# A change to a kernel

A Trainium2 kernel in raw Bass for eight cores. Each change is traced through the code before it is run; then its result is given, and at the end why.

## The inputs

From the reference program:

~~~python
D_MODEL = 2048
BATCH = 1
SEQ = 256
DEPTH = 1
HEAD_DIM = 128
MIX_WIDTH = D_MODEL
DIFF_WIDTH = MIX_WIDTH // 4
DIL_WIDTH = MIX_WIDTH - DIFF_WIDTH
N_DIL_HEADS = DIL_WIDTH // HEAD_DIM
DIL_CONFIGS = ((128, 1), (512, 4), (2048, 16))
DIL_BLOCK = 64
DIFF_QK_DIM = 64
DIFF_V_DIM = 2 * DIFF_QK_DIM
N_DIFF_HEADS = DIFF_WIDTH // DIFF_V_DIM
DIFF_QK_WIDTH = N_DIFF_HEADS * 2 * DIFF_QK_DIM
IN_WIDTH = 3 * DIL_WIDTH + 2 * DIFF_QK_WIDTH + DIFF_WIDTH
Q_BLOCK = 128
ROPE_THETA = 500000.0
ROPE_FRACTION = 4
PEER_HEADS = 8
PEER_N_KEYS = 128
PEER_N_EXPERTS = PEER_N_KEYS * PEER_N_KEYS
PEER_KEY_DIM = 256
PEER_TOPK = 16
PEER_TOKEN_BLOCK = 64
LN_EPS = 1e-5
NEG_BIG = -1e30
DEEPNORM_ALPHA = (2.0 * DEPTH) ** 0.25
DEEPNORM_BETA = (8.0 * DEPTH) ** -0.25
kernel_name = "hybrid_dilated_diffattn_peer_encoder_layer"
_drawn_inputs = setup_inputs
def setup_inputs(seed: int = 0) -> dict:
    key = jax.random.key(seed)
    ks = jax.random.split(key, 20)
    f32 = jnp.float32
    def nrm(k, shape, scale):
        return jax.random.normal(k, shape, f32) * scale
    col_scale = jnp.concatenate([
        jnp.ones((2 * DIL_WIDTH,), f32), jnp.full((DIL_WIDTH,), DEEPNORM_BETA, f32),
        jnp.ones((2 * DIFF_QK_WIDTH,), f32), jnp.full((DIFF_WIDTH,), DEEPNORM_BETA, f32)])
    return {
        "x": nrm(ks[0], (BATCH, SEQ, D_MODEL), 1.0),
        "ln_emb_g": 1.0 + nrm(ks[1], (D_MODEL,), 0.02),
        "ln_emb_b": nrm(ks[2], (D_MODEL,), 0.02),
        "w_in": nrm(ks[3], (DEPTH, D_MODEL, IN_WIDTH), D_MODEL ** -0.5) * col_scale,
        "dil_norm_g": 1.0 + nrm(ks[4], (DEPTH, HEAD_DIM), 0.02),
        "lambda_q1": nrm(ks[5], (DEPTH, DIFF_QK_DIM), 0.1),
        "lambda_k1": nrm(ks[6], (DEPTH, DIFF_QK_DIM), 0.1),
        "lambda_q2": nrm(ks[7], (DEPTH, DIFF_QK_DIM), 0.1),
        "lambda_k2": nrm(ks[8], (DEPTH, DIFF_QK_DIM), 0.1),
        "subln_g": 1.0 + nrm(ks[9], (DEPTH, DIFF_V_DIM), 0.02),
        "w_out": nrm(ks[10], (DEPTH, MIX_WIDTH, D_MODEL), MIX_WIDTH ** -0.5 * DEEPNORM_BETA),
        "ln1_g": 1.0 + nrm(ks[11], (DEPTH, D_MODEL), 0.02),
        "ln1_b": nrm(ks[12], (DEPTH, D_MODEL), 0.02),
        "peer_w_query": nrm(ks[13], (DEPTH, D_MODEL, PEER_HEADS * PEER_KEY_DIM), D_MODEL ** -0.5),
        "peer_sub_keys": nrm(ks[14], (DEPTH, PEER_HEADS, 2, PEER_N_KEYS, PEER_KEY_DIM // 2), (PEER_KEY_DIM // 2) ** -0.5),
        "peer_u": nrm(ks[15], (DEPTH, PEER_N_EXPERTS, D_MODEL), D_MODEL ** -0.5),
        "peer_v": nrm(ks[16], (DEPTH, PEER_N_EXPERTS, D_MODEL), DEEPNORM_BETA),
        "ln2_g": 1.0 + nrm(ks[17], (DEPTH, D_MODEL), 0.02),
        "ln2_b": nrm(ks[18], (DEPTH, D_MODEL), 0.02),
    }
def setup_inputs(seed=0):
    import zlib
    import numpy as np
    out = dict(_drawn_inputs(seed))
    spreads = {}
    factors = {'lambda_q1': 8.0, 'subln_g': 3.18, 'ln2_g': 2.822, 'ln2_b': 2.841}
    for name, (base, spread) in spreads.items():
        noise = np.random.default_rng([zlib.crc32(name.encode()), seed]).standard_normal(out[name].shape)
        drawn = base * np.exp(spread * noise) if base else spread * noise
        out[name] = __import__('jax').numpy.asarray(drawn.astype(out[name].dtype))
    for name, factor in factors.items():
        out[name] = (out[name] * factor).astype(out[name].dtype)
    return out
~~~

## The kernel

This version passes the check below. Parts that the changes do not touch are left out, as marked.

~~~python
import math
import numpy as np
import concourse.bass as bass
# ... lines 4 to 10 stand in the diff
CORES = 8
P = 128
D = 2048
S = 256
OWN = S // CORES
T = S // P
KT = D // P
N = P // OWN
W = D // N
PER = W // P
DH = 128
DIL_HEADS = 12
DIFF_HEADS = 4
HEADS = DIL_HEADS + DIFF_HEADS
GROUPS = HEADS // N
DIFF_DQ = 64
ROPE_THETA = 500000.0
HALF_DIL = DH // 4 // 2
HALF_DIFF = DIFF_DQ // 4 // 2
ROPE_W = 2 * HALF_DIL + 2 * HALF_DIFF
ROT = 2 * HALF_DIL
# ... lines 32 to 44 left out
assert MAP_ROT == 2 * HALF_DIFF and HEADS_ROT == P and DIFF_HEADS == N and GROUPS == PER
TILES = KT
ROT_TILES = D * HEADS * ROT // (P * D)
QUERY_TILES = TILES // GROUPS
# ... lines 49 to 52 left out
BATCHES = GROUPS + 1
Q0 = ROT_TILES
FRONT = ROT_TILES + QUERY_TILES
# ... lines 56 to 65 stand in the diff
C_ROPE = C_MASK + S
C_ROPEQ = C_ROPE + T * ROPE_W
C_IOTA = C_ROPEQ + ROPE_W
C_CHUNK = C_IOTA + TOPK
C_CHUNKT = C_CHUNK + N
C_END = C_CHUNKT + P
def row_group(n, block):
    return block + (block >= n)
def rot_tile(i):
    return 2 * i
def tile_of(n, r):
    return n - (n > r)
def core_order(core):
    return (np.arange(S) + OWN * core) % S
def shape_constants(core):
    c = np.zeros((P, C_END), np.float32)
    part = np.arange(P)
    pos = core_order(core)
    c[:, C_ID:C_ID + P] = np.eye(P, dtype=np.float32)
    c[:, C_SAME:C_SAME + P] = part[:, None] % OWN == part[None, :] % OWN
    q, k = pos[:OWN, None], pos[None, :]
    count = np.zeros((OWN, S), np.int64)
# ... lines 88 to 91 left out
    c[:, C_MASK:C_MASK + S] = np.tile(log_count, (N, 1))
# ... lines 93 to 98 left out
    rope = np.concatenate(rope, axis=1).astype(np.float32)
    c[:, C_ROPE:C_ROPEQ] = rope.reshape(T, P, ROPE_W).transpose(1, 0, 2).reshape(P, T * ROPE_W)
# ... lines 101 to 107 stand in the diff
        self.eng, self.sem, self.n = eng, sem, 0
    def step(self, ins):
# ... lines 110 to 112 left out
    def done(self, ins):
        self.eng.wait_ge(self.sem, self.step(ins))
def encoder_layer(nc, x, emb_gb, constants, w_k_rot, w_k, w_q, w_v, w_out, w_query, head_gain, lambdas, ln_gains,
                  keys_t, peer_u, peer_v, out):
    KB = 1024
    at = [16512]
    def take(name, shape, dt=F32):
        size = 4 * int(np.prod(shape[1:]))
        t = nc.alloc_sbuf_tensor_at(name, shape, dt, offset=at[0])
        at[0] += size + -size % 32
        return t
    def over(name, shape, offset, dt=F32):
        return nc.alloc_sbuf_tensor_at(name, shape, dt, offset=offset)
    cst = take("cst", [P, C_END])
    gain_h = take("gain_h", [P, 2, DH])
    lams = take("lams", [P, 8])
    q_rest = take("q_rest", [P, 2, DH])
    q_turned = take("q_turned", [P, ROT])
    q_rot = take("q_rot", [P, 2, N, ROT])
    qT_rest = take("qT_rest", [P, BATCHES, P])
    qT_rot = take("qT_rot", [P, BATCHES, P])
    mhalf = take("mhalf", [P, 4])
    meanvar = take("meanvar", [P, T, 2])
    rstd = take("rstd", [P, T, 2])
# ... lines 137 to 139 left out
    neg_max = take("neg_max", [P, BATCHES])
    den = take("den", [P, BATCHES])
    rden = take("rden", [P, BATCHES])
    sumsq = take("sumsq", [P, PER])
    rms = take("rms", [P, 2, PER])
# ... lines 145 to 164 stand in the diff
    mixT = over("mixT", [P, PER, P], SMALL + 4 * KB)
    h1 = over("h1", [P, W], SMALL + 6 * KB)
    h1T = over("h1T", [P, PER, P], SMALL + 8 * KB)
    query = over("query", [P, PER, P], SMALL)
    queryT = over("queryT", [P, PER, P], SMALL + 2 * KB)
    key_s = over("key_s", [P, UNITS, 2, N_KEYS], SMALL + 4 * KB)
# ... lines 171 to 188 stand in the diff
    top_i = take("top_i", [P, UNITS, 2, TOPK], U32)
    top_if = take("top_if", [P, UNITS, 2, TOPK])
# ... lines 191 to 205 left out
    wide_spread = take("wide_spread", [P, N, 6])
    wide_stats = take("wide_stats", [P, 6])
# ... lines 208 to 214 stand in the diff
    rows = [over(f"rows{i}", [P, D], HT + i * 4 * D if i < FREE_SLOTS else
                 RING + (LAST_TILES + i - FREE_SLOTS) % SLOTS * 4 * D) for i in range(ROW_SLOTS)]
# ... lines 217 to 225 stand in the diff
    const_in, gain_h_in, lam_in, gain_rows_in, keys_in = (sem(n) for n in (
        "const_in", "gain_h_in", "lam_in", "gain_rows_in", "keys_in"))
    w_in = [sem(f"w_in{s}") for s in range(SLOTS)]
    w_used = sem("w_used")
# ... lines 230 to 247 stand in the diff
        "squares", "eps", "root", "normed", "turned", "copied"))
    gain_spread, gain_out = sem("gain_spread"), sem("gain_out")
    residual = sem("residual")
    wide_st, wide_sum, wide_var, wide_root = (sem("wide_" + n) for n in ("stats", "sums", "var", "root"))
    h1_done, h1_turned, h1_copied = sem("h1_done"), sem("h1_turned"), sem("h1_copied")
    e_out, e_turned, e_copied, ks_done, ks_out = (sem("query_" + n) for n in (
        "out", "turned", "copied", "scored", "scores_out"))
# ... lines 255 to 259 left out
    def load(eng, tile):
        if tile < FRONT:
            i, j = divmod(tile, 2)
# ... lines 263 to 269 left out
        return eng.dma_start(slot(tile)[:], source).then_inc(w_in[tile % SLOTS], 16)
    def slot(tile):
        return ring[tile % SLOTS]
    def wait_tile(eng, tile):
        eng.wait_ge(w_in[tile % SLOTS], 16 * (tile // SLOTS + 1))
    def wait_used(eng, tile):
        i, j = divmod(tile, 2)
        if tile < FRONT and j == 0:
            eng.wait_ge(k_used, (i + 1) * (KT // ROT_TILES))
        elif tile < FRONT:
            eng.wait_ge(w_used, i + 1)
        else:
            eng.wait_ge(w_used, tile - ROT_TILES + 1)
# ... lines 283 to 291 stand in the diff
    GAIN_AFTER = {0: 2, 2: 3}
    H_BANKS = (6, 7)
# ... lines 294 to 298 left out
    P_BANKS = (0, 1)
    def turn_bank(j):
        return bank[H_BANKS[j % 2]][:]
    def query_tile(g, kt):
        return rot_tile(kt // KTS) + 1 if g == 0 else Q0 + g * GROUP + kt // KTS
# ... lines 304 to 307 left out
    def wait_weighted(eng, b):
        if b == 0:
            eng.wait_ge(qw_done, 1)
        else:
            wait_used(eng, key_tile(b, KEY_TILES - 1))
# ... lines 313 to 316 left out
    def batches_of(g):
        return slice(0, 2) if g == 0 else slice(g + 1, g + 2)
    def query_bank(g):
        return bank[Q_BANKS[0 if g == 0 else 1]]
# ... lines 321 to 326 left out
    def score_bank(b):
        return bank[Q_BANKS[1] if b == BATCHES - 1 else SCORE_BANK][:, 0:S]
    def qwT(b):
# ... lines 330 to 341 stand in the diff
    X_BANKS = (0, 2, 4, 6)
    QUERY_BANK, QUERY_T_BANK, KEY_S_BANK = (3, 4), (5, 6), (7, 1)
    DIL_SCALE, DIFF_SCALE = DH ** -0.5, DIFF_DQ ** -0.5
    def token_rows(n):
        return slice(n * OWN, (n + 1) * OWN)
    with nc.Block() as block:
        @block.sync
        def _(sp):
            x_v = x.rearrange("(t p) d -> p t d", p=P)
            for t in range(T):
                sp.dma_start(h[:, t, :], x_v[:, t, :]).then_inc(x_in[t], 16)
            for tile in range(ALL_TILES):
                if tile >= SLOTS:
                    wait_used(sp, tile - SLOTS)
                load(sp, tile)
                if tile == O0 - 1 + SLOTS:
# ... lines 358 to 362 left out
        def _(pool):
# ... lines 364 to 367 left out
            nc.gpsimd.tensor_tensor(rstd[:, :, 1], rstd[:, :, 0], mhalf[:, 0:T], ALU.pow).then_inc(emb_root, 1)
# ... lines 369 to 371 left out
            nc.gpsimd.tensor_tensor(rms[:, 1, :], rms[:, 0, :], mhalf[:, 0:PER], ALU.pow).then_inc(o_root, 1)
            pool.wait_ge(wide_var, 1)
            nc.gpsimd.tensor_tensor(rstd[:, 0, 1:2], rstd[:, 0, 0:1], mhalf[:, 0:1], ALU.pow).then_inc(wide_root, 1)
            for g in range(2 * PICKS):
# ... lines 376 to 379 left out
                if FREE_SLOTS <= g < ROW_SLOTS:
                    wait_used(pool, LAST_TILES + g - FREE_SLOTS)
# ... lines 382 to 389 left out
        def _(act):
            for i, row in enumerate(emb_rows):
                act.dma_start(row[:], emb_gb[:, i]).then_inc(emb_in[i], 16)
            act.dma_start(cst[:], constants).then_inc(const_in, 16)
            act.dma_start(gain_h[:], head_gain).then_inc(gain_h_in, 16)
            act.dma_start(lamv[:], lambdas.partition_broadcast(P)).then_inc(lam_in, 16)
# ... lines 396 to 420 stand in the diff
                if g == 0:
                    for to, first, last in ((q_rest[r, 0, 0:80], 0, 80), (q_rest[r, 1, 80:DH], 80, DH)):
                        nc.scalar.activation(to, queries_of[r, first:last], ACT.Copy, scale=DIFF_SCALE).then_inc(q_out_act, 1)
                else:
                    nc.scalar.activation(q_rest[r, 0, :], queries_of[r, 0:DH], ACT.Copy, scale=DIL_SCALE
                                         ).then_inc(q_out_act, 1)
                for n in (0, 1):
                    nc.scalar.copy(q_turned[token_rows(n), :], queries_of[token_rows(n), n * ROT:(n + 1) * ROT]
                                   ).then_inc(q_out_act, 1)
            def queries_copied(g):
                act.wait_ge(q_rest_turned, g + 1)
                nc.scalar.copy(qT_rest[:, batches_of(g), :], rest_turn_bank(g).rearrange("p (b q) -> p b q", q=P)
                               ).then_inc(q_rest_copied, 1)
            def rotated_queries_copied(g):
                act.wait_ge(q_rot_turned, g + 1)
                nc.scalar.copy(qT_rot[:, batches_of(g), :], rot_turn_bank(g).rearrange("p (b q) -> p b q", q=P)
                               ).then_inc(q_rot_copied, 1)
            def qw_out(b):
                wait_weighted(act, b)
# ... lines 440 to 450 stand in the diff
                                     accum_out=den[:, b:b + 1]).then_inc(exped, 1)
            act.wait_ge(map_zeros, 2)
            queries_out(0)
            wait_used(act, rot_tile(ROT_TILES - 1))
            nc.scalar.copy(k_rows[:, 0, :], bank[K_BANKS[0]][:]).then_inc(k_out_act, 1)
# ... lines 456 to 508 stand in the diff
                                     ).then_inc(o_squares, 1)
            act.wait_ge(o_turned, 1)
            nc.scalar.copy(mixT[:], bank[0][:].rearrange("p (i q) -> p i q", i=PER)).then_inc(o_copied, 1)
            for j in range(4):
                act.wait_ge(gain_spread, j + 1)
                nc.scalar.copy(gains[:, j, :], bank[2 + j][:]).then_inc(gain_out, 1)
            act.wait_ge(h1_turned, 1)
            nc.scalar.copy(h1T[:], bank[2][:].rearrange("p (i q) -> p i q", i=PER)).then_inc(h1_copied, 1)
            for u in range(UNITS):
                wait_used(act, E0 + (u + 1) * KT // UNITS - 1)
                nc.scalar.copy(query[:, 2 * u:2 * u + 2, :], bank[QUERY_BANK[u]][:, 0:2 * P].rearrange(
                    "p (c e) -> p c e", c=2)).then_inc(e_out, 1)
                act.wait_ge(e_turned, u + 1)
                nc.scalar.copy(queryT[:, 2 * u:2 * u + 2, :], bank[QUERY_T_BANK[u]][:, 0:2 * P].rearrange(
                    "p (c q) -> p c q", c=2)).then_inc(e_copied, 1)
                act.wait_ge(ks_done, u + 1)
                nc.scalar.copy(key_s[:, u, :, :], bank[KEY_S_BANK[u]][:, 0:2 * N_KEYS].rearrange(
                    "p (c n) -> p c n", c=2)).then_inc(ks_out, 1)
                if u == 0:
                    for n, b in enumerate(X_BANKS):
                        act.wait_ge(x_spread, n + 1)
                        nc.scalar.copy(x_rep[:, n * W:(n + 1) * W], bank[b][:]).then_inc(x_out, 1)
# ... lines 531 to 543 left out
        def _(dve):
# ... lines 545 to 554 left out
            def norm_pair(j):
                c = slice(j * 2 * P, (j + 1) * 2 * P)
                q, in_bank = j // 2, slice(j % 2 * 2 * P, (j % 2 + 1) * 2 * P)
                dve.wait_ge(emb_g_spread, q + 1)
                for t in range(T):
                    n = step_of(nc.vector.scalar_tensor_tensor(h[:, t, c], h[:, t, c], meanvar[:, t, 0:1],
                                                               bank[G_BANKS[q]][:, in_bank], ALU.subtract, ALU.mult))
                dve.wait_ge(chain.sem, n)
                dve.wait_ge(emb_b_out, q + 1)
                if j == 0:
                    dve.wait_ge(emb_root, 1)
                for t in range(T):
                    nc.vector.scalar_tensor_tensor(h[:, t, c], h[:, t, c], rstd[:, t, 1:2], emb_b[:, c],
                                                   ALU.mult, ALU.add).then_inc(emb_normed, 1)
            def rotation(x1, x2, cos, sin, tmp1, tmp2, last=None):
# ... lines 570 to 575 left out
                def sums():
                    step_of(nc.vector.tensor_tensor(x1, x1, tmp2, ALU.subtract))
# ... lines 578 to 583 left out
            def key_rotation(first, heads, width, half, tab, tmp):
                v = k_rows[:, :, first:first + heads * width].rearrange("p t (a w) -> p t a w", w=width)
                tabs = cst[:, C_ROPE:C_ROPEQ].rearrange("p (t w) -> p t w", t=T)
                shape = [P, T, heads, half]
                cos, sin = (tabs[:, :, tab + c * half:tab + (c + 1) * half].unsqueeze(2).broadcast_to(shape)
                            for c in range(2))
# ... lines 590 to 614 stand in the diff
                for n in (2, 3):
                    nc.vector.tensor_copy(q_turned[token_rows(n), :], queries_of[token_rows(n), n * ROT:(n + 1) * ROT]
                                          ).then_inc(q_out_dve, 1)
                if g == 0:
                    for to, first, last in ((q_rest[r, 0, 0:48], 0, 48), (q_rest[r, 1, 48:DH], 48, DH)):
                        nc.vector.tensor_scalar(to, queries_of[r, first:last], DIFF_SCALE, None, ALU.mult
                                                ).then_inc(q_out_dve, 1)
                else:
                    nc.vector.tensor_scalar(q_rest[r, 0, :], queries_of[r, 0:DH], DIL_SCALE, None, ALU.mult
                                            ).then_inc(q_out_dve, 1)
            def query_rotation(g):
                maps = maps_of(g)
                width, half, tab = ROT // maps, HALF_DIL // maps, 2 * HALF_DIL * (maps - 1)
                v = q_turned[:].rearrange("p (a w) -> p a w", a=maps)
                shape = [P, maps, half]
                cos, sin = (cst[:, C_ROPEQ + tab + k * half:C_ROPEQ + tab + (k + 1) * half].unsqueeze(1)
# ... lines 631 to 637 left out
                for m in range(maps):
                    part = slice(m * width, (m + 1) * width)
                    shape = [P, N, width]
                    nc.vector.scalar_tensor_tensor(
                        q_rot[:, m, :, part], q_turned[:, part].unsqueeze(1).broadcast_to(shape),
                        DIFF_SCALE if g == 0 else DIL_SCALE,
                        cst[:, C_CHUNK:C_CHUNK + N].unsqueeze(2).broadcast_to(shape), ALU.mult, ALU.mult
                        ).then_inc(q_roped, 1)
            def qw_out(b):
                wait_weighted(dve, b)
# ... lines 648 to 658 stand in the diff
                    nc.vector.tensor_tensor_reduce(probs[:, b, :], score_bank(b), cst[:, C_MASK:C_MASK + S], -1.0, -LOWEST,
                                                   ALU.add, ALU.min, neg_max[:, b:b + 1]).then_inc(maxed, 1)
                else:
                    done(nc.vector.tensor_scalar(probs[:, b, :], score_bank(b), -1.0, None, ALU.mult))
# ... lines 663 to 681 left out
            def lambda_difference():
                dve.wait_ge(lam_exps, 1)
                done(nc.vector.tensor_tensor(lams[:, 4:5], lams[:, 3:4], lams[:, 2:3], ALU.subtract))
                done(nc.vector.tensor_scalar(lams[:, 5:6], lams[:, 4:5], LAM_INIT, None, ALU.subtract))
            dve.wait_ge(map_zeros, 2)
            queries_out(0)
            wait_used(dve, rot_tile(ROT_TILES - 1))
# ... lines 689 to 691 left out
            for stage in (key_rotation(DIFF_HEADS * ROT, DIL_HEADS, ROT, HALF_DIL, 0, k_rope_tmp[:, 0])
                          + key_rotation(0, 2 * DIFF_HEADS, MAP_ROT, HALF_DIFF, 2 * HALF_DIL, k_rope_tmp[:, 1])):
# ... lines 694 to 700 stand in the diff
                                      ).then_inc(k_copied, 1)
# ... lines 702 to 750 stand in the diff
            dve.wait_ge(o_root, 1)
            for i, b in enumerate(O_BANKS):
                nc.vector.scalar_tensor_tensor(mixed[:, i, :], bank[b][:, 0:DH], rms[:, 1, i:i + 1],
                                               gain_h[:, 1 if i == 0 else 0, :], ALU.mult, ALU.mult).then_inc(o_normed, 1)
            def wide_norm(which, source, buf, sums, marks):
                done(nc.vector.bn_stats(wide_stats[:], source[:]))
                nc.vector.tensor_tensor(wide_spread[:], wide_stats[:].unsqueeze(1).broadcast_to([P, N, 6]),
                                        cst[:, C_CHUNK:C_CHUNK + N].unsqueeze(2).broadcast_to([P, N, 6]), ALU.mult
# ... lines 759 to 764 left out
                done(nc.vector.scalar_tensor_tensor(buf[:], source[:], meanvar[:, 0, 0:1], gains[:, 2 * which, :],
                                                    ALU.subtract, ALU.mult))
# ... lines 767 to 846 left out
        def _(pe):
# ... lines 848 to 857 left out
            def spread_row(part, q, in_bank, mark):
                pe.wait_ge(emb_in[part], 16)
                nc.tensor.matmul(bank[in_bank][:], one_row[:], emb_rows[part][:, q * 512:(q + 1) * 512],
# ... lines 861 to 872 left out
            pe.wait_ge(const_in, 16)
# ... lines 874 to 880 stand in the diff
                        ins = nc.tensor.transpose(turn_bank(j)[:, k * S + t * P:k * S + (t + 1) * P],
# ... lines 882 to 897 stand in the diff
                    if kt % KTS == 0:
# ... lines 899 to 905 stand in the diff
            turn_h(0)
            pe.wait_ge(emb_b_out, 4)
# ... lines 908 to 914 stand in the diff
                    spread_gain(GAIN_AFTER[j])
# ... lines 916 to 920 left out
                ins.then_inc(q_rest_turned, 1)
# ... lines 922 to 928 stand in the diff
                ins.then_inc(q_rot_turned, 1)
            turn_queries(0)
            def turn_keys():
                pe.wait_ge(k_roped, 2)
                for n in range(N):
                    for t in range(T):
                        c = n % 2 * S + t * P
# ... lines 936 to 939 left out
            def weights_of_queries(b, between=None):
# ... lines 941 to 950 left out
                for step in range(N):
                    if step > 0:
                        pe.wait_ge(qw_stepped, b * (N - 1) + step)
                    for r in range(N):
                        rows_r, c = slice(r * BLOCK, (r + 1) * BLOCK), (r - step) % N
                        for n in range(N):
# ... lines 957 to 960 left out
                            ins = nc.tensor.matmul(
                                bank[QW_BANKS[c]][n * OWN:(n + 1) * OWN, :],
                                qT_rest[rows_r, b, n * OWN:(n + 1) * OWN],
                                slot(key_tile(b, tile_of(n, r)))[rows_r, c * W:(c + 1) * W],
# ... lines 965 to 972 left out
                    ins.then_inc(w_used, KEY_TILES)
# ... lines 974 to 980 stand in the diff
            def scores(b, between=None, first=0, last=KT):
                if b == 0:
                    pe.wait_ge(k_copied, 2)
                if first == 0 and 1 <= b < BATCHES - 1:
                    pe.wait_ge(maxed, b)
                if b == BATCHES - 1:
# ... lines 987 to 998 stand in the diff
                    return
                pe.wait_ge(q_rot_copied, group_of(b) + 1)
                nc.tensor.matmul(score_bank(b), qT_rot[:, b, :], kT[:, group_of(b), :], start=False, stop=True
                                 ).then_inc(scored, 1)
            def turn_probs(g):
                pe.wait_ge(weighed, g + 2)
                for k in range(T):
                    ins = nc.tensor.transpose(bank[P_BANKS[k]][:, g * P:(g + 1) * P], probs[:, g + 1, k * P:(k + 1) * P],
                                              ident)
                return ins
            def turn_first_probs(kt):
                if kt == KT // 2:
                    for g in range(GROUPS - 1):
                        ins = turn_probs(g)
                    ins.then_inc(p_turned, 1)
# ... lines 1014 to 1041 left out
            weights_of_queries(4, scores_of(3))
            turn_rotated_queries(3)
# ... lines 1044 to 1064 stand in the diff
                weigh_tokens(d, LAST if d < Z_AHEAD else ALL).then_inc(z_done, 1)
            def values(kt):
                wait_tile(pe, V0 + kt)
                pe.wait_ge(z_act if kt % 2 == 0 else z_dve, kt // 2 + 1)
                for i, b in enumerate(O_BANKS):
                    for n in range(N):
                        c = (i * N + n) * DH
                        ins = nc.tensor.matmul(bank[b][n * OWN:(n + 1) * OWN, 0:DH],
                                               zT[:, kt, i * P + n * OWN:i * P + (n + 1) * OWN],
                                               slot(V0 + kt)[:, c:c + DH], start=(kt == 0), stop=(kt == KT - 1))
# ... lines 1075 to 1079 left out
            for d in range(KT + BEHIND):
                if d < KT:
                    whole_z(d)
                if d >= BEHIND:
# ... lines 1084 to 1092 stand in the diff
            for i in range(PER):
                pe.wait_ge(o_normed, i + 1)
# ... lines 1095 to 1100 left out
            for n in range(N):
                nc.tensor.matmul(bank[1][n * OWN:(n + 1) * OWN, :], ident[0:OWN, 0:OWN],
                                 h[0:OWN, 0, n * W:(n + 1) * W], start=True, stop=False)
            spread_gains((3,))
            pe.wait_ge(o_copied, 1)
            for kt in range(KT):
                i, n = divmod(kt, N)
# ... lines 1108 to 1218 left out
~~~

## The check

Each version is built for the chip and then run in the instruction-level simulator with its race detector on. The run must end, and the outputs must be finite and agree with the reference within bounds. A version can fail by a data race, a semaphore race, a deadlock, NaN or inf, wrong values, a read of memory that it has not written, or a refusal by the build. The simulator fills memory that was never written with NaN and refuses most reads of bytes that still belong to an earlier tile.

## Change 1, to the kernel above

~~~diff
--- before.py
+++ after.py
@@ -4,7 +4,6 @@
 from concourse import mybir
 from concourse.alu_op_type import AluOpType as ALU
 F32 = mybir.dt.float32
-F32R = mybir.dt.float32r
 U32 = mybir.dt.uint32
 ACT = mybir.ActivationFunctionType
 AX_X = mybir.AxisListType.X
@@ -56,10 +55,8 @@
 GROUP = QUERY_TILES + KEY_TILES
 V0 = Q0 + GROUPS * GROUP
 O0, E0 = V0 + TILES, V0 + 2 * TILES
-HI_BUFS = 4
-Z_BUFS = 4
 Z_AHEAD = 3
-SLOTS = 12
+SLOTS = 16
 C_ID = 0
 C_SAME = C_ID + P
 C_MASK = C_SAME + P
@@ -101,7 +98,8 @@
     c[:, C_ROPEQ:C_IOTA] = np.tile(rope[:OWN], (N, 1))
     c[:, C_IOTA:C_CHUNK] = np.arange(TOPK)
     c[part, C_CHUNK + part // OWN] = 1.0
-    c[part // OWN, C_CHUNKT + part] = 1.0
+    for j in range(N):
+        c[j * OWN + part // OWN, C_CHUNKT + part] = 1.0
     return c
 class Chain:
     def __init__(self, eng, sem):
@@ -145,20 +143,18 @@
     at[0] += -at[0] % 64
     h = take("h", [P, T, D])
     HT = at[0]
-    hT = take("hT", [P, KT, 2, S], F32R)
+    hT = take("hT", [P, KT, S])
     QW = at[0]
     qw = take("qw", [P, D])
-    qwT_even = take("qwT_even", [P, 2, KT, P], F32R)
+    qwT_even = take("qwT_even", [P, KT, P])
     STAGE = at[0]
-    qwT_odd = take("qwT_odd", [P, 2, KT, P], F32R)
+    qwT_odd = take("qwT_odd", [P, KT, P])
     SMALL = at[0]
     kT = take("kT", [P, GROUPS, S])
     probs = take("probs", [P, BATCHES, S])
-    own_hT = take("own_hT", [P, KT, OWN])
     at[0] += -at[0] % 64
     RING = at[0]
     ring = [take(f"ring{i}", [P, D]) for i in range(SLOTS)]
-    ring_lo = [over(f"ring_lo{i}", [P, D], RING + 4 * D * rot_tile(i), F32R) for i in range(ROT_TILES)]
     assert at[0] <= 224 * KB, at[0]
     mixed = over("mixed", [P, PER, DH], SMALL)
     square = over("square", [P, PER, DH], SMALL + 2 * KB)
@@ -171,18 +167,16 @@
     final = over("final", [P, W], SMALL)
     emb_b = over("emb_b", [P, D], STAGE)
     k_rows = over("k_rows", [P, T, HEADS * ROT], STAGE)
-    probsT_parts = over("probsT_parts", [P, 2, T, GROUPS * P], STAGE + 4 * KB, F32R)
+    probsT = over("probsT", [P, T, GROUPS * P], STAGE)
     x_rep = over("x_rep", [P, D], STAGE)
-    emb_rows = [over(f"emb_row{i}", [1, D], place) for i, place in enumerate((QW + 16 * KB, STAGE + 8 * KB))]
-    w_hi = over("w_hi", [P, HI_BUFS, HEADS * ROT], QW + 8 * KB, F32R)
+    emb_rows = [over(f"emb_row{i}", [1, D], place) for i, place in enumerate((QW, QW + 8 * KB))]
     lamv = over("lamv", [P, 4, DIFF_DQ], SMALL + 4 * KB)
     one_row = over("one_row", [1, P], SMALL + 5 * KB)
     emb_stats = over("emb_stats", [P, T, 4, 6], SMALL + 5 * KB + 512)
     k_rope_tmp = over("k_rope_tmp", [P, 2, 2, T * DIL_HEADS * HALF_DIL], QW)
-    z_h = over("z_h", [P, Z_BUFS, 2, T, P], QW, F32R)
     zT = over("zT", [P, KT, PER * P], HT)
-    gain_rows = over("gain_rows", [N, 4, W], QW + 8 * KB)
-    gains = over("gains", [P, 4, W], QW + 16 * KB)
+    gain_rows = over("gain_rows", [P, W], STAGE + 4 * KB)
+    gains = over("gains", [P, 4, W], QW + 8 * KB)
     PICK, KEYS = HT - 16 * KB, HT - 8 * KB
     at[0] = PICK
     top_v = take("top_v", [P, UNITS, 2, TOPK])
@@ -208,7 +202,7 @@
     assert at[0] <= KEYS
     keysT = over("keysT", [P, 2 * PEER_HEADS, N_KEYS], KEYS)
     spread_coef = over("spread_coef", [P, PICKS, OWN], KEYS)
-    FREE_SLOTS = (QW + 16 * KB - HT) // (4 * D)
+    FREE_SLOTS = (QW + 8 * KB - HT) // (4 * D)
     ROW_SLOTS = FREE_SLOTS + SLOTS
     ALL_TILES = E0 + TILES
     LAST_TILES = ALL_TILES - SLOTS
@@ -217,9 +211,7 @@
     bank = [nc.alloc_psum_tensor(f"bank{b}", [P, W], F32) for b in range(8)]
     ident = cst[:, C_ID:C_ID + P]
     same = cst[:, C_SAME:C_SAME + P]
-    chunkT = cst[0:N, C_CHUNKT:C_CHUNKT + P]
-    def f(ap):
-        return ap.bitcast(F32)
+    chunkT = cst[:, C_CHUNKT:C_CHUNKT + P]
     sem = nc.alloc_semaphore
     x_in = [sem(f"x_in{t}") for t in range(T)]
     emb_in = [sem("emb_g_in"), sem("emb_b_in")]
@@ -230,18 +222,17 @@
     fills, map_zeros = sem("fills"), sem("map_zeros")
     emb_g_spread, emb_b_spread, emb_b_out = sem("emb_g_spread"), sem("emb_b_spread"), sem("emb_b_out")
     emb_var, emb_root, emb_normed = sem("emb_var"), sem("emb_root"), sem("emb_normed")
-    h_turned, h_hi, h_lo = sem("h_turned"), sem("h_hi"), sem("h_lo")
-    wk_hi, wk_lo, k_used = sem("wk_hi"), sem("wk_lo"), sem("k_used")
+    h_turned, h_copied, k_used = sem("h_turned"), sem("h_copied"), sem("k_used")
     k_out_act, k_out_dve, k_roped, k_turned, k_copied = (sem("k_" + n) for n in (
         "out_act", "out_dve", "roped", "turned", "copied"))
     lam_sums, lam_exps = sem("lam_sums"), sem("lam_exps")
     q_out_act, q_out_dve, q_roped, q_rest_turned, q_rest_copied, q_rot_turned, q_rot_copied = (sem("q_" + n) for n in (
         "out_act", "out_dve", "roped", "rest_turned", "rest_copied", "rot_turned", "rot_copied"))
     qw_stepped, qw_done, qw_act, qw_dve = (sem("qw_" + n) for n in ("stepped", "done", "out_act", "out_dve"))
-    qw_turned, qwT_hi, qwT_lo = sem("qw_turned"), sem("qwT_hi"), sem("qwT_lo")
+    qw_turned, qwT_act, qwT_dve = sem("qw_turned"), sem("qwT_copied_act"), sem("qwT_copied_dve")
     scored, maxed, exped, weighed, p_turned = (sem("att_" + n) for n in (
         "scored", "maxed", "exped", "weighed", "turned"))
-    pT_hi, pT_lo, zh_hi, zh_lo = sem("att_hi"), sem("att_lo"), sem("z_h_hi"), sem("z_h_lo")
+    pT_act, pT_dve = sem("att_copied_act"), sem("att_copied_dve")
     z_done, z_act, z_dve = sem("z_done"), sem("z_copied_act"), sem("z_copied_dve")
     o_done = sem("o_done")
     o_squares, o_eps, o_root, o_normed, o_turned, o_copied = (sem("o_" + n) for n in (
@@ -283,9 +274,6 @@
     def rot_weights(kt):
         i, part = divmod(kt, KT // ROT_TILES)
         return ring[rot_tile(i)][:, part * HEADS * ROT:(part + 1) * HEADS * ROT]
-    def rot_weights_low(kt):
-        i, part = divmod(kt, KT // ROT_TILES)
-        return ring_lo[i][:, part * HEADS * ROT:(part + 1) * HEADS * ROT]
     def wait_row(eng, g):
         eng.wait_ge(row_in[g % ROW_SLOTS], 16 * (g // ROW_SLOTS + 1))
     G_BANKS, B_BANKS = (4, 5, 4, 5), (0, 1, 0, 1)
@@ -330,12 +318,12 @@
         return qwT_odd if b % 2 else qwT_even
     def wide_turn_bank(b, c):
         return bank[TURN_BANKS[(b * N + c) % 2]][:]
-    def qwT_part(b, c, part):
-        return (qwT(b)[:, part, c * PER:(c + 1) * PER, :],
+    def qwT_part(b, c):
+        return (qwT(b)[:, c * PER:(c + 1) * PER, :],
                 wide_turn_bank(b, c).rearrange("p (k q) -> p k q", k=PER))
+    def wait_qwT(eng, b, c):
+        eng.wait_ge(qwT_dve if c % 2 else qwT_act, b * N // 2 + c // 2 + 1)
     ALL, FIRST, LAST = slice(0, GROUPS * P), slice(0, (GROUPS - 1) * P), slice((GROUPS - 1) * P, GROUPS * P)
-    def h_tile(d):
-        return h[:, :, d * P:(d + 1) * P]
     def z_bank(d):
         return bank[(2, 3, 5, 4)[d % 4]]
     O_BANKS = (0, 1, 6, 7)
@@ -396,25 +384,12 @@
             def bias_out(q):
                 act.wait_ge(emb_b_spread, q + 1)
                 nc.scalar.copy(emb_b[:, q * 512:(q + 1) * 512], bank[B_BANKS[q]][:]).then_inc(emb_b_out, 1)
-            def weight_hi(kt):
-                wait_tile(act, rot_tile(kt // (KT // ROT_TILES)))
-                if kt >= HI_BUFS:
-                    act.wait_ge(k_used, kt - HI_BUFS + 1)
-                nc.scalar.copy(w_hi[:, kt % HI_BUFS, :], rot_weights(kt)).then_inc(wk_hi, 1)
-            bias_out(0)
-            bias_out(1)
-            weight_hi(0)
-            bias_out(2)
-            weight_hi(1)
-            bias_out(3)
+            for q in range(4):
+                bias_out(q)
             for j in range(KT // 2):
                 act.wait_ge(h_turned, j + 1)
-                turned = turn_bank(j).rearrange("p (k s) -> p k s", k=2)
-                nc.scalar.copy(own_hT[:, 2 * j:2 * j + 2, :], turned[:, :, 0:OWN])
-                nc.scalar.copy(hT[:, 2 * j:2 * j + 2, 0, :], turned).then_inc(h_hi, 1)
-                if j + 1 < KT // 2:
-                    weight_hi(2 * j + 2)
-                    weight_hi(2 * j + 3)
+                nc.scalar.copy(hT[:, 2 * j:2 * j + 2, :], turn_bank(j).rearrange("p (k s) -> p k s", k=2)
+                               ).then_inc(h_copied, 1)
             def queries_out(g):
                 wait_used(act, query_tile(g, KT - 1))
                 r, queries_of = slice(0, P // 2), query_bank(g)
@@ -440,11 +415,11 @@
                 act.wait_ge(qw_turned, b * N)
                 for c in range(0, N, 2):
                     nc.scalar.copy(qw[:, c * W:(c + 1) * W], bank[QW_BANKS[c]][:]).then_inc(qw_act, 1)
-            def qwT_high(b):
-                for c in range(N):
+            def qwT_out(b):
+                for c in range(0, N, 2):
                     act.wait_ge(qw_turned, b * N + c + 1)
-                    to, turned = qwT_part(b, c, 0)
-                    nc.scalar.copy(to, turned).then_inc(qwT_hi, 1)
+                    to, turned = qwT_part(b, c)
+                    nc.scalar.copy(to, turned).then_inc(qwT_act, 1)
             def exponentials(b):
                 act.wait_ge(maxed, b + 1)
                 nc.scalar.activation(probs[:, b, :], probs[:, b, :], ACT.Exp, bias=neg_max[:, b:b + 1], scale=-1.0,
@@ -456,53 +431,42 @@
             queries_copied(0)
             act.wait_ge(k_roped, 2)
             qw_out(0)
-            qwT_high(0)
+            qwT_out(0)
             act.wait_ge(lam_sums, 2)
             nc.scalar.activation(lams[:, 2:4], lams[:, 0:2], ACT.Exp).then_inc(lam_exps, 1)
             qw_out(1)
             rotated_queries_copied(0)
-            qwT_high(1)
+            qwT_out(1)
             queries_out(1)
             queries_copied(1)
             exponentials(0)
             qw_out(2)
             rotated_queries_copied(1)
-            qwT_high(2)
+            qwT_out(2)
             queries_out(2)
             queries_copied(2)
             exponentials(1)
             qw_out(3)
             rotated_queries_copied(2)
-            qwT_high(3)
+            qwT_out(3)
             queries_out(3)
             queries_copied(3)
             exponentials(2)
             qw_out(4)
             rotated_queries_copied(3)
-            qwT_high(4)
+            qwT_out(4)
             exponentials(3)
-            def h_high(d):
-                if d < Z_BUFS:
-                    act.wait_ge(qw_turned, BATCHES * N)
-                else:
-                    act.wait_ge(z_done, d - Z_BUFS + 1)
-                nc.scalar.copy(z_h[:, d % Z_BUFS, 0], h_tile(d)).then_inc(zh_hi, 1)
-            def probs_high(part, columns):
+            def probs_out(part, columns):
                 act.wait_ge(p_turned, part + 1)
-                for k in range(T):
-                    nc.scalar.copy(probsT_parts[:, 0, k, columns], bank[P_BANKS[k]][:, columns]).then_inc(pT_hi, 1)
-            for d in range(Z_BUFS):
-                h_high(d)
-            probs_high(0, FIRST)
+                nc.scalar.copy(probsT[:, 0, columns], bank[P_BANKS[0]][:, columns]).then_inc(pT_act, 1)
+            probs_out(0, FIRST)
             exponentials(BATCHES - 1)
-            act.dma_start(gain_rows[:], ln_gains).then_inc(gain_rows_in, 16)
-            probs_high(1, LAST)
-            for d in range(KT):
-                if d + Z_BUFS < KT:
-                    h_high(d + Z_BUFS)
-                if d % 2 == 0:
-                    act.wait_ge(z_done, d + 1)
-                    nc.scalar.copy(zT[:, d, :], z_bank(d)[:]).then_inc(z_act, 1)
+            for j in range(4):
+                act.dma_start(gain_rows[j * OWN:j * OWN + N, :], ln_gains[:, j]).then_inc(gain_rows_in, 16)
+            probs_out(1, LAST)
+            for d in range(0, KT, 2):
+                act.wait_ge(z_done, d + 1)
+                nc.scalar.copy(zT[:, d, :], z_bank(d)[:]).then_inc(z_act, 1)
             for i, b in enumerate(O_BANKS):
                 act.wait_ge(o_done, i + 1)
                 nc.scalar.activation(square[:, i, :], bank[b][:, 0:DH], ACT.Square, accum_out=sumsq[:, i:i + 1]
@@ -590,25 +554,8 @@
                 tmps = [tmp[:, c, 0:T * heads * half].rearrange("p (t a w) -> p t a w", t=T, a=heads)
                         for c in range(2)]
                 return rotation(v[:, :, :, 0:half], v[:, :, :, half:2 * half], cos, sin, *tmps, k_roped)
-            def turned_lo(j):
-                dve.wait_ge(h_hi, j + 1)
-                nc.vector.tensor_tensor(hT[:, 2 * j:2 * j + 2, 1, :], turn_bank(j).rearrange("p (k s) -> p k s", k=2),
-                                        f(hT[:, 2 * j:2 * j + 2, 0, :]), ALU.subtract).then_inc(h_lo, 1)
-            def weight_lo(kt):
-                dve.wait_ge(wk_hi, kt + 1)
-                nc.vector.tensor_tensor(rot_weights_low(kt), rot_weights(kt), f(w_hi[:, kt % HI_BUFS, :]),
-                                        ALU.subtract).then_inc(wk_lo, 1)
-            norm_pair(0)
-            norm_pair(1)
-            weight_lo(0)
-            weight_lo(1)
-            turned_lo(0)
-            for j in range(1, KT // 2):
-                if j + 1 < KT // 2:
-                    norm_pair(j + 1)
-                turned_lo(j)
-                weight_lo(2 * j)
-                weight_lo(2 * j + 1)
+            for j in range(KT // 2):
+                norm_pair(j)
             def queries_out(g):
                 wait_used(dve, query_tile(g, KT - 1))
                 r, queries_of = slice(P // 2, P), query_bank(g)
@@ -648,11 +595,11 @@
                 dve.wait_ge(qw_turned, b * N)
                 for c in range(1, N, 2):
                     nc.vector.tensor_copy(qw[:, c * W:(c + 1) * W], bank[QW_BANKS[c]][:]).then_inc(qw_dve, 1)
-            def qwT_low(b):
-                for c in range(N):
-                    dve.wait_ge(qwT_hi, b * N + c + 1)
-                    high, turned = qwT_part(b, c, 0)
-                    nc.vector.tensor_tensor(qwT_part(b, c, 1)[0], turned, f(high), ALU.subtract).then_inc(qwT_lo, 1)
+            def qwT_out(b):
+                for c in range(1, N, 2):
+                    dve.wait_ge(qw_turned, b * N + c + 1)
+                    to, turned = qwT_part(b, c)
+                    nc.vector.tensor_copy(to, turned).then_inc(qwT_dve, 1)
             def maxima(b):
                 dve.wait_ge(scored, b + 1)
                 if group_of(b) > 0:
@@ -694,7 +641,7 @@
                 stage()
             dve.wait_ge(k_roped, 2)
             qw_out(0)
-            qwT_low(0)
+            qwT_out(0)
             for half, b in enumerate(KT_BANKS):
                 dve.wait_ge(k_turned, half + 1)
                 nc.vector.tensor_copy(kT[:, 2 * half:2 * half + 2, :], bank[b][:].rearrange("p (n s) -> p n s", n=2)
@@ -702,49 +649,39 @@
             query_rotation(0)
             lambda_sums()
             qw_out(1)
-            qwT_low(1)
+            qwT_out(1)
             lambda_difference()
             queries_out(1)
             maxima(0)
             query_rotation(1)
             weigh(0)
             qw_out(2)
-            qwT_low(2)
+            qwT_out(2)
             queries_out(2)
             maxima(1)
             query_rotation(2)
             weigh(1)
             qw_out(3)
-            qwT_low(3)
+            qwT_out(3)
             queries_out(3)
             maxima(2)
             query_rotation(3)
             weigh(2)
             qw_out(4)
-            qwT_low(4)
+            qwT_out(4)
             maxima(3)
             weigh(3)
-            def h_low(d):
-                dve.wait_ge(zh_hi, d + 1)
-                nc.vector.tensor_tensor(z_h[:, d % Z_BUFS, 1], h_tile(d), f(z_h[:, d % Z_BUFS, 0]), ALU.subtract
-                                        ).then_inc(zh_lo, 1)
-            def probs_low(part, columns):
-                for k in range(T):
-                    dve.wait_ge(pT_hi, T * part + k + 1)
-                    nc.vector.tensor_tensor(probsT_parts[:, 1, k, columns], bank[P_BANKS[k]][:, columns],
-                                            f(probsT_parts[:, 0, k, columns]), ALU.subtract).then_inc(pT_lo, 1)
-            for d in range(Z_BUFS):
-                h_low(d)
-            probs_low(0, FIRST)
+            def probs_out(part, columns):
+                dve.wait_ge(p_turned, part + 1)
+                nc.vector.tensor_copy(probsT[:, 1, columns], bank[P_BANKS[1]][:, columns]).then_inc(pT_dve, 1)
+            probs_out(0, FIRST)
             maxima(BATCHES - 1)
             weigh(BATCHES - 1)
-            probs_low(1, LAST)
-            for d in range(KT):
-                if d + Z_BUFS < KT:
-                    h_low(d + Z_BUFS)
-                if d % 2 == 1:
-                    dve.wait_ge(z_done, d + 1)
-                    nc.vector.tensor_copy(zT[:, d, :], z_bank(d)[:]).then_inc(z_dve, 1)
+            probs_out(1, LAST)
+            for d in range(1, KT, 2):
+                dve.wait_ge(z_done, d + 1)
+                nc.vector.tensor_copy(zT[:, d, :], z_bank(d)[:]).then_inc(z_dve, 1)
+            dve.wait_ge(z_done, KT)
             nc.vector.tensor_scalar(h[0:OWN, 0, :], h[0:OWN, 0, :], ALPHA, None, ALU.mult).then_inc(residual, 1)
             dve.wait_ge(o_squares, PER)
             nc.vector.tensor_scalar(rms[:, 0, :], sumsq[:], 1.0 / DH, LN_EPS, ALU.mult, ALU.add).then_inc(o_eps, 1)
@@ -874,7 +811,7 @@
             def turn_h(j):
                 pe.wait_ge(emb_normed, T * (j + 1))
                 if j >= len(H_BANKS):
-                    pe.wait_ge(h_lo, j - len(H_BANKS) + 1)
+                    pe.wait_ge(h_copied, j - len(H_BANKS) + 1)
                 for k in range(2):
                     kt = 2 * j + k
                     for t in range(T):
@@ -882,16 +819,12 @@
                                                   h[:, t, kt * P:(kt + 1) * P], ident)
                 ins.then_inc(h_turned, 1)
             def rotated_keys(j):
-                pe.wait_ge(h_lo, j + 1)
                 for k in range(2):
                     kt = 2 * j + k
-                    pe.wait_ge(wk_lo, kt + 1)
-                    w_high, w_low = w_hi[:, kt % HI_BUFS, :], rot_weights_low(kt)
+                    wait_tile(pe, rot_tile(kt // (KT // ROT_TILES)))
                     for t, b in enumerate(K_BANKS):
-                        high, low = (hT[:, kt, part, t * P:(t + 1) * P] for part in range(2))
-                        nc.tensor.matmul(bank[b][:], high, w_high, start=(kt == 0), stop=False)
-                        nc.tensor.matmul(bank[b][:], high, w_low, start=False, stop=False)
-                        ins = nc.tensor.matmul(bank[b][:], low, w_high, start=False, stop=(kt == KT - 1))
+                        ins = nc.tensor.matmul(bank[b][:], hT[:, kt, t * P:(t + 1) * P], rot_weights(kt),
+                                               start=(kt == 0), stop=(kt == KT - 1))
                     ins.then_inc(k_used, 1)
             def queries(g, first, last):
                 for kt in range(first, last):
@@ -899,7 +832,7 @@
                         wait_tile(pe, query_tile(g, kt))
                     for n in range(N):
                         c = (kt % KTS * N + n) * DH
-                        ins = nc.tensor.matmul(query_bank(g)[n * OWN:(n + 1) * OWN, 0:DH], own_hT[:, kt, :],
+                        ins = nc.tensor.matmul(query_bank(g)[n * OWN:(n + 1) * OWN, 0:DH], hT[:, kt, 0:OWN],
                                                slot(query_tile(g, kt))[:, c:c + DH], start=(kt == 0), stop=(kt == KT - 1))
                     if kt % KTS == KTS - 1:
                         ins.then_inc(w_used, 1)
@@ -908,7 +841,7 @@
             for j in range(KT // 2):
                 if j + 1 < KT // 2:
                     turn_h(j + 1)
-                pe.wait_ge(h_hi, j + 1)
+                pe.wait_ge(h_copied, j + 1)
                 queries(0, 2 * j, 2 * j + 2)
                 rotated_keys(j)
                 if j in GAIN_AFTER:
@@ -922,7 +855,7 @@
             def turn_rotated_queries(g):
                 pe.wait_ge(q_roped, g + 2)
                 if g == 0:
-                    pe.wait_ge(qwT_lo, N)
+                    wait_qwT(pe, 0, N - 1)
                 for m in range(maps_of(g)):
                     ins = nc.tensor.transpose(rot_turn_bank(g)[:, m * P:(m + 1) * P],
                                               q_rot[:, m].rearrange("p n w -> p (n w)"), ident)
@@ -974,7 +907,7 @@
             def turn_weights(b, c):
                 pe.wait_ge(qw_dve if c % 2 else qw_act, b * N // 2 + c // 2 + 1)
                 if b * N + c >= 2:
-                    pe.wait_ge(qwT_lo, b * N + c - 1)
+                    wait_qwT(pe, *divmod(b * N + c - 2, N))
                 if b == 1 and c == 1:
                     pe.wait_ge(q_rot_copied, 1)
                 turn_wide(wide_turn_bank(b, c), qw[:, c * W:(c + 1) * W]).then_inc(qw_turned, 1)
@@ -987,12 +920,8 @@
                     pe.wait_ge(q_rot_copied, GROUPS)
                 for kt in range(first, last):
                     if kt % PER == 0:
-                        pe.wait_ge(qwT_lo, b * N + kt // PER + 1)
-                    w_high, w_low = (qwT(b)[:, part, kt, :] for part in range(2))
-                    high, low = (hT[:, kt, part, :] for part in range(2))
-                    nc.tensor.matmul(score_bank(b), w_high, high, start=(kt == 0), stop=False)
-                    nc.tensor.matmul(score_bank(b), w_high, low, start=False, stop=False)
-                    nc.tensor.matmul(score_bank(b), w_low, high, start=False, stop=False)
+                        wait_qwT(pe, b, kt // PER)
+                    nc.tensor.matmul(score_bank(b), qwT(b)[:, kt, :], hT[:, kt, :], start=(kt == 0), stop=False)
                     if between:
                         between(kt)
                 if last < KT:
@@ -1044,21 +973,18 @@
             scores(3, lambda kt: turn_weights(4, (kt - 5) // 3) if kt in (5, 8, 11, 14) else None, first=STEPS)
             scores(4, turn_first_probs)
             def weigh_tokens(d, columns):
-                pe.wait_ge(zh_lo, d + 1)
                 for k in range(T):
-                    high, low = (z_h[:, d % Z_BUFS, part, k, :] for part in range(2))
-                    p_high, p_low = (probsT_parts[:, part, k, columns] for part in range(2))
-                    o = z_bank(d)[:, columns]
-                    nc.tensor.matmul(o, high, p_high, start=(k == 0), stop=False)
-                    nc.tensor.matmul(o, high, p_low, start=False, stop=False)
-                    ins = nc.tensor.matmul(o, low, p_high, start=False, stop=(k == T - 1))
+                    ins = nc.tensor.matmul(z_bank(d)[:, columns], h[:, k, d * P:(d + 1) * P], probsT[:, k, columns],
+                                           start=(k == 0), stop=(k == T - 1))
                 return ins
-            pe.wait_ge(pT_lo, T)
+            pe.wait_ge(pT_act, 1)
+            pe.wait_ge(pT_dve, 1)
             weigh_tokens(0, FIRST)
             turn_probs(GROUPS - 1).then_inc(p_turned, 1)
             for d in range(1, Z_AHEAD):
                 weigh_tokens(d, FIRST)
-            pe.wait_ge(pT_lo, 2 * T)
+            pe.wait_ge(pT_act, 2)
+            pe.wait_ge(pT_dve, 2)
             def whole_z(d):
                 if d >= 4:
                     pe.wait_ge(z_act if d % 2 == 0 else z_dve, d // 2 - 1)
@@ -1084,9 +1010,10 @@
                     values(d - BEHIND)
             def spread_gains(which):
                 for j in which:
-                    nc.tensor.matmul(bank[2 + j][:], chunkT, gain_rows[:, j, :], start=True, stop=True
+                    rows_j = slice(j * OWN, j * OWN + N)
+                    nc.tensor.matmul(bank[2 + j][:], chunkT[rows_j, :], gain_rows[rows_j, :], start=True, stop=True
                                      ).then_inc(gain_spread, 1)
-            pe.wait_ge(gain_rows_in, 16)
+            pe.wait_ge(gain_rows_in, 64)
             pe.wait_ge(z_act, KT // 2)
             pe.wait_ge(z_dve, KT // 2)
             spread_gains((0, 1))
~~~

### Trace

1. Diff inventory, in order.
 - `F32R`, `HI_BUFS`, `Z_BUFS` go, and `SLOTS` becomes 16.
 - `C_CHUNKT` is filled at rows j*32 + n.
 - `hT`, `qwT_even` and `qwT_odd` lose their high/low halves. `own_hT` and `ring_lo` go.
 - `probsT` sits at STAGE, `emb_rows` at QW and QW + 8 KB, `gain_rows` at STAGE + 4 KB, `gains` at QW + 8 KB. `FREE_SLOTS` changes.
 - Semaphores: `h_copied`, `qwT_act`, `qwT_dve`, `pT_act`, `pT_dve`.
 - ACT makes plain copies; DVE loses its subtractions and takes odd `c` and `probsT[:, 1]`.
 - PE issues single fp32 matmuls. Gain spreads use four partition groups and wait for 64.

2. Constants. W = 512, PER = 4, KT = 16, OWN = 32, N = 4, T = 2. Row j*32 + part//32 with column part is 1, so `chunkT[j*32:j*32+4]` is the selector. `gain_rows[j*32:j*32+4]` starts on the same partitions 0, 32, 64, 96. The four DMAs each add 16 and PE waits for all 64, so no partial count matters. This closes.

3. Space. The old large block was h 16384, hT 32768, qw 8192, two qwT 32768, kT 4096, probs 5120, own_hT 2048 and ring 98304, giving 199680. The new one is 16384 + 16384 + 8192 + 16384 + 4096 + 5120 + 131072 = 197632. It shrinks by 2048, which exceeds any change in 64-byte rounding, and `C_END` is unchanged. The assert on `at[0]` holds.

4. `qwT` counts. ACT increments at c = 0 and 2, DVE at c = 1 and 3. `wait_qwT` asks b*2 + c//2 + 1: for (0,0) ACT 1, for (2,3) DVE 6, for (4,3) DVE 10. `turn_weights` reuses a bank two turns later and waits for index b*N+c-2, of the same parity. These match.

5. Front loop. `turn_h(j)` for j = 2 waits `h_copied` 1, and for j = 7 waits 6. `queries` and `rotated_keys` run after `h_copied >= j+1`, and `rotated_keys` now waits for the ring tile itself. `hT[:, kt, 0:OWN]` was written by the same copy. `k_used` comes on the matmul that reads the raw tile, so its release follows the read.

6. Attention buffers. `probsT` is 4096 bytes inside `qwT_odd`. It is written after `p_turned`, raised at kt = 8 of `scores(4)`, which reads `qwT_even`. `scores(3)`, the last user of the odd buffer, precedes it on PE, and the Trainium skill's TensorE page says matmuls complete in program order. ACT reads bank 0 and DVE bank 1, and PE writes the LAST columns only after `pT_act` and `pT_dve` reach 1. This closes.

7. Is `gains` at HT + 24 KB to 32 KB in conflict with `zT`? `zT` is 16*512*4 = 32768 bytes from HT, so its kt 12 to 15 share those bytes. ACT writes gains only after `gain_spread`, and PE issues those matmuls after the `values` loop. In-order PE completion closes it. `FREE_SLOTS` = (16384 + 8192)/8192 = 3, so free rows end exactly where gains begin. DVE's ALPHA write into `h` is covered by `dve.wait_ge(z_done, KT)`.

8. Do the fixed offsets above SMALL still fit below the ring? `kT` takes 4096 bytes and `probs` 5120, so SMALL + 9216 is reached. Formerly `own_hT` added 2048, reaching 11264. With it gone, RING is SMALL + 9216, plus at most 32 for rounding to 64. The untouched line `h1T = over("h1T", [P, PER, P], SMALL + 8 * KB)` needs 4*128*4 = 2048 bytes, so it spans SMALL + 8192 to SMALL + 10240. About 1024 bytes of `h1T` now lie in the first bytes of `ring[0]`. The other printed overlays there, `h1` ending at 8192 and `key_s` at 6144, stay below.

9. What does `ring[0]` hold then? `ALL_TILES = E0 + TILES` with TILES = 16 = SLOTS, so the last sixteen tiles, the whole query-weight set E0 to E0+15, occupy every slot once, slot 0 among them, whatever E0 is. SP issues that slot's load after `wait_used(sp, tile - SLOTS)`, which names a tile of the output projection. Its DMA writes all 8192 bytes per partition and signals `w_in[0]`.

10. What orders that DMA against the `h1T` copy? ACT runs `act.wait_ge(h1_turned, 1)` and then `nc.scalar.copy(h1T[:], ...)`. It has no wait on `w_in[0]` for the E tile. `h1` depends on the output projection, whose releases permit the DMA to start, but no printed wait joins its completion to the copy. The DMA can thus be in flight while ACT writes the same bytes. The DMA page of the Trainium skill gives only the full completion increment as evidence of landing. The PE lines after 1108 are left out; a wait on this tile placed ahead of the h1 transposes could carry it to ACT.

11. Even with such an order, one side loses. If ACT writes last, slot 0's first 256 fp32 columns carry `h1T` in place of weights. If the DMA writes last, chunks 2 and 3 of `h1T` carry weights. Both contents are needed by the query projection that waits at `wait_used(act, E0 + ...)`. No schedule leaves both intact.

12. Forecast. Copies, counts, banks and the gain spread hold. The fault is the removed `own_hT` room under `h1T`: an ACT write and a ring DMA write meet in `ring[0]` with no order between them. The race detector should report this write pair before the damaged values reach an output. Wrong values would be second.

Verdict before the run: it fails with a data race (chance of passing: 5 in 100).

### Result

The version failed with a data race.

~~~text
RaceCondition: Single-core race (core 0)
WRITE(h1T_95) without proper synchronization with prior op WRITE(ring0_75) that updates w_in0 to 80, but this WRITE only waited on w_in0 >= 64. The prior op is SDMA packets on HWDGE queue of SP (qSPDynamicHW) engines 0,1,2,3,4,5,6,7,8,9,10,11,12,13,14,15 (#67 on engine 0).
Prior Instruction I-273 :  SP DMACopy wait:S[w_used]>=45 out=[dt.float32@ring0_75_set:[[2048, 128], [1, 2048]]] in=[dt.float32@w_query_set:[[2048, 128], [1, 2048]]] queue=qSPDynamicHW mode=Copy oob_is_err=True cce_op=AluOpType.bypass single_packet=False ant_dge_precooked=True  update:S[w_in0]+=16
Current Instruction I-738 : ACT TensorCopy wait:S[h1_turned]>=1 out=[dt.float32@h1T_95_set:[[512, 128], [1, 512]]] in=[dt.float32@bank2_set:[[512, 128], [1, 512]]]  update:S[h1_copied]++1
~~~

## Trying a fix

Steps 8 to 10 found it: `h1T` (I-738) spills past SMALL + 9216 into `ring[0]`, whose I-273 load raises `w_in0` to 80 against 64 observed. The repair must keep 10 KB between SMALL and RING; padding there avoids ordering two live buffers.

~~~diff
--- before.py
+++ after.py
@@ -153,4 +153,5 @@
     kT = take("kT", [P, GROUPS, S])
     probs = take("probs", [P, BATCHES, S])
+    at[0] = SMALL + 10 * KB
     at[0] += -at[0] % 64
     RING = at[0]
~~~

With RING at or above SMALL + 10240, `h1T` ends before `ring[0]`, and the other printed overlays above SMALL end lower. The pad costs 1024 bytes of the 2048 saved, so the 224 KB assert still holds. Sixteen slots, single copies and all counts stay. The remaining risk is a later fault hidden by this race, in the gather rows or a left-out overlay; the printed orders there look sound, so a pass is likely. Chance of passing: 88 in 100.

The patched version passed the check.

The run confirms that the pad removes the fault and that no second fault was hidden behind it; it was not run on a chip. The patch cures by separating the bytes and adds no order. It gives up 1024 of the 2048 bytes saved and no part of the change. The repair need not be this pad: the 10 KB between `SMALL` and `RING` are required only while `h1T` keeps its offset. No printed assert compares the overlays' ends with `RING`.

## Why change 1 failed

The deciding rule is the message's: two writes to the same bytes need an order between them. That a DMA has landed only at its full count is the Trainium skill's DMA rule. Before the change, the 2048 bytes of `own_hT` put `RING` at `SMALL` + 11264, beyond the end of `h1T`, so neither write needed to wait for the other.

By the code a chip would be harmed: tile 64 and `h1T` are both needed by the query projection, and whichever write is last destroys part of the other. Not run on a chip.

The trace in hindsight. The forecast was right, and by the real cause. Step 8 decided it with the space count, and steps 9 and 10 named the very pair in the message; these three hold.

Step 10 left a doubt, that a wait among the left-out PE lines might carry the load's completion to ACT. The message settles it: the copy had no such wait behind it. Step 11, that no order keeps both contents, follows from the printed overlap and was not run. The trace named no separate second fault: the wrong values of step 12 would come from the same overlap, which the patched version lacks.

To carry over. When a change removes or shrinks a buffer placed in sequence, recompute the end of every fixed-offset overlay anchored before it against the start of the next live buffer, overlays on untouched lines included.
